# Re-timing of the start-up phase: input transposes, w_in scaling and splitting, and the staging loads of the first loop trips

A Trainium2 kernel in Tile, reviewed for correctness before it was run.

## The reference

~~~python
import jax, jax.numpy as jnp
from jax import lax
import numpy as np
D_MODEL = 1024
BATCH = 1
SEQ = 512
DEPTH = 1
DEC_BATCH = 1
DEC_SEQ = 1024
PAST_LEN = 128
CONV_W = D_MODEL // 2
POOL_W = D_MODEL // 2
N_POOL_GROUPS = 4
POOL_GC = POOL_W // N_POOL_GROUPS
POOL_WINDOWS = (2, 4, 8, 16)
KERNEL_SIZE = 31
IN_COLS = 2 * CONV_W + POOL_W
N_EXPERTS = 16
CAPACITY_FACTOR = 2
D_EXPERT = 2 * D_MODEL
PLE_DIM = 256
EPS = 1e-6
kernel_name = "hybrid_conv_pool_ec_encoder"
def rmsnorm(x, g):
    xf = x.astype(jnp.float32)
    y = xf * lax.rsqrt(jnp.mean(xf * xf, axis=-1, keepdims=True) + EPS)
    return (y * g.astype(jnp.float32)).astype(x.dtype)
def layernorm(x, g, b):
    xf = x.astype(jnp.float32)
    mu = jnp.mean(xf, axis=-1, keepdims=True)
    var = jnp.mean(jnp.square(xf - mu), axis=-1, keepdims=True)
    y = (xf - mu) * lax.rsqrt(var + EPS)
    return (y * g.astype(jnp.float32) + b.astype(jnp.float32)).astype(x.dtype)
def conv_module(za, zg, conv_k, conv_b, ln_g, ln_b):
    u = za * jax.nn.sigmoid(zg)
    pad = KERNEL_SIZE // 2
    u = lax.conv_general_dilated(u, conv_k.astype(u.dtype), window_strides=(1,),
                                 padding=[(pad, pad)],
                                 dimension_numbers=("NWC", "WIO", "NWC"),
                                 feature_group_count=CONV_W)
    u = u + conv_b
    u = layernorm(u, ln_g, ln_b)
    return jax.nn.silu(u)
def centred_mean_minus_self(u, w):
    L = u.shape[1]
    uf = u.astype(jnp.float32)
    c = jnp.cumsum(uf, axis=1)
    c = jnp.concatenate([jnp.zeros_like(c[:, :1]), c], axis=1)
    t = jnp.arange(L)
    lo = jnp.maximum(t - w // 2, 0)
    hi = jnp.minimum(t + w // 2 - 1, L - 1)
    s = jnp.take(c, hi + 1, axis=1) - jnp.take(c, lo, axis=1)
    cnt = (hi - lo + 1).astype(jnp.float32)[None, :, None]
    return (s / cnt - uf).astype(u.dtype)
def pool_module(zp, pool_w, pool_scale):
    B, L, _ = zp.shape
    zg = zp.reshape(B, L, N_POOL_GROUPS, POOL_GC)
    pooled = jnp.stack([centred_mean_minus_self(zg[:, :, g], POOL_WINDOWS[g])
                        for g in range(N_POOL_GROUPS)], axis=2)
    y = jnp.einsum("blgc,gcd->blgd", pooled, pool_w) * pool_scale
    return y.reshape(B, L, POOL_W)
def expert_choice_moe(h, w_router, w_gate, w_up, w_down):
    B, L, D = h.shape
    n_tok = B * L
    t = h.reshape(n_tok, D)
    probs = jax.nn.softmax((t @ w_router).astype(jnp.float32), axis=-1)
    cap = CAPACITY_FACTOR * n_tok // N_EXPERTS
    gates, idx = lax.top_k(probs.T, cap)
    xe = jnp.take(t, idx, axis=0)
    a = jnp.einsum("ecd,edf->ecf", xe, w_gate)
    b = jnp.einsum("ecd,edf->ecf", xe, w_up)
    ye = jnp.einsum("ecf,efd->ecd", jax.nn.silu(a) * b, w_down)
    ye = ye * gates[..., None].astype(ye.dtype)
    out = jnp.zeros_like(t).at[idx.reshape(-1)].add(ye.reshape(-1, D))
    return out.reshape(B, L, D)
def run_trunk(x, p, norm1_g, w_in, conv_k, conv_b, conv_ln_g, conv_ln_b, pool_w, pool_scale,
              w_out, norm2_g, w_router, w_gate, w_up, w_down, w_ple, w_pg, b_pg, final_g):
    for i in range(DEPTH):
        h = rmsnorm(x, norm1_g[i])
        z = h @ w_in[i]
        za = z[..., :CONV_W]
        zg = z[..., CONV_W:2 * CONV_W]
        zp = z[..., 2 * CONV_W:]
        yc = conv_module(za, zg, conv_k[i], conv_b[i], conv_ln_g[i], conv_ln_b[i])
        yp = pool_module(zp, pool_w[i], pool_scale[i])
        x = x + jnp.concatenate([yc, yp], axis=-1) @ w_out[i]
        x = x + expert_choice_moe(rmsnorm(x, norm2_g[i]), w_router[i], w_gate[i], w_up[i], w_down[i])
        gate = jax.nn.sigmoid(x @ w_pg[i] + b_pg[i])
        x = x + gate * (p[i] @ w_ple[i])
    return rmsnorm(x, final_g)
def setup_inputs(seed: int = 0) -> dict:
    key = jax.random.key(seed)
    ks = jax.random.split(key, 24)
    f = jnp.float32
    nrm = lambda k, shape, scale: jax.random.normal(k, shape, f) * scale
    return {
        "x_prompt": nrm(ks[0], (BATCH, SEQ, D_MODEL), 1.0),
        "x_sample": nrm(ks[1], (DEC_BATCH, DEC_SEQ, D_MODEL), 1.0),
        "p_prompt": nrm(ks[2], (DEPTH, BATCH, SEQ, PLE_DIM), 1.0),
        "p_sample": nrm(ks[3], (DEPTH, DEC_BATCH, DEC_SEQ, PLE_DIM), 1.0),
        "norm1_g": 1.0 + nrm(ks[4], (DEPTH, D_MODEL), 0.02),
        "w_in": nrm(ks[5], (DEPTH, D_MODEL, IN_COLS), D_MODEL ** -0.5),
        "conv_k": nrm(ks[6], (DEPTH, KERNEL_SIZE, 1, CONV_W), KERNEL_SIZE ** -0.5),
        "conv_b": nrm(ks[7], (DEPTH, CONV_W), 0.02),
        "conv_ln_g": 1.0 + nrm(ks[8], (DEPTH, CONV_W), 0.02),
        "conv_ln_b": nrm(ks[9], (DEPTH, CONV_W), 0.02),
        "pool_w": nrm(ks[10], (DEPTH, N_POOL_GROUPS, POOL_GC, POOL_GC), POOL_GC ** -0.5),
        "pool_scale": 1.0 + nrm(ks[11], (DEPTH, N_POOL_GROUPS, POOL_GC), 0.1),
        "w_out": nrm(ks[12], (DEPTH, D_MODEL, D_MODEL), D_MODEL ** -0.5),
        "norm2_g": 1.0 + nrm(ks[13], (DEPTH, D_MODEL), 0.02),
        "w_router": nrm(ks[14], (DEPTH, D_MODEL, N_EXPERTS), D_MODEL ** -0.5),
        "w_gate": nrm(ks[15], (DEPTH, N_EXPERTS, D_MODEL, D_EXPERT), D_MODEL ** -0.5),
        "w_up": nrm(ks[16], (DEPTH, N_EXPERTS, D_MODEL, D_EXPERT), D_MODEL ** -0.5),
        "w_down": nrm(ks[17], (DEPTH, N_EXPERTS, D_EXPERT, D_MODEL), D_EXPERT ** -0.5),
        "w_ple": nrm(ks[18], (DEPTH, PLE_DIM, D_MODEL), PLE_DIM ** -0.5),
        "w_pg": nrm(ks[19], (DEPTH, D_MODEL, D_MODEL), D_MODEL ** -0.5),
        "b_pg": nrm(ks[20], (DEPTH, D_MODEL), 0.02),
        "final_g": 1.0 + nrm(ks[21], (D_MODEL,), 0.02),
    }
def reference(x_prompt, x_sample, p_prompt, p_sample, norm1_g, w_in, conv_k, conv_b, conv_ln_g,
              conv_ln_b, pool_w, pool_scale, w_out, norm2_g, w_router, w_gate, w_up, w_down,
              w_ple, w_pg, b_pg, final_g):
    y_prompt = run_trunk(x_prompt, p_prompt, norm1_g, w_in, conv_k, conv_b, conv_ln_g, conv_ln_b,
                         pool_w, pool_scale, w_out, norm2_g, w_router, w_gate, w_up, w_down,
                         w_ple, w_pg, b_pg, final_g)
    y_sample = run_trunk(x_sample, p_sample, norm1_g, w_in, conv_k, conv_b, conv_ln_g, conv_ln_b,
                         pool_w, pool_scale, w_out, norm2_g, w_router, w_gate, w_up, w_down,
                         w_ple, w_pg, b_pg, final_g)
    return (y_prompt, y_sample)
_drawn_inputs = setup_inputs
def setup_inputs(seed=0):
    import zlib
    import numpy as np
    out = dict(_drawn_inputs(seed))
    spreads = {}
    factors = {'norm1_g': 3.583,
     'conv_b': 3.83,
     'conv_ln_g': 5.438,
     'conv_ln_b': 6.709,
     'norm2_g': 4.704,
     'b_pg': 200.0,
     'final_g': 20.769}
    for name, (base, spread) in spreads.items():
        noise = np.random.default_rng([zlib.crc32(name.encode()), seed]).standard_normal(out[name].shape)
        drawn = base * np.exp(spread * noise) if base else spread * noise
        out[name] = __import__('jax').numpy.asarray(drawn.astype(out[name].dtype))
    for name, factor in factors.items():
        out[name] = (out[name] * factor).astype(out[name].dtype)
    return out
~~~

## The kernel before

This version passed the check below.

Parts that the change does not touch are left out, as marked.

~~~python
from contextlib import ExitStack
import concourse.bass as bass
from concourse import mybir
from concourse._compat import with_exitstack
F32 = mybir.dt.float32
F32R = mybir.dt.float32r
BF16 = mybir.dt.bfloat16
I32 = mybir.dt.int32
U32 = mybir.dt.uint32
AF = mybir.ActivationFunctionType
OP = mybir.AluOpType
AX = mybir.AxisListType
PSUM = bass.MemoryType.PSUM
SBUF = bass.MemoryType.SB
P = 128
D = 1024
KD = D // P
LP, LS = 512, 1024
T = LP + LS
CW = 512
KS = 31
NE = 16
FE = 2048
KF = FE // P
CP, CS = 64, 128
PLE = 256
EPS = 1e-6
NQ4 = 4
KP = 4 * NQ4
@with_exitstack
def encoder(ctx: ExitStack, tc, xp, xs_, pp, ps_, norm1_g, w_in, conv_k, conv_b, ln_g, ln_b, pool_w,
# ... lines 32 to 51 left out
    def lpool(name, bufs, st=None):
        return (st or lft).enter_context(tc.tile_pool(name=name, bufs=bufs, side="left"))
    def rpool(name, bufs, st=None):
        return (st or rgt).enter_context(tc.tile_pool(name=name, bufs=bufs, side="right"))
    const = rpool("const", 1)
    small = rpool("small", 4)
    ident = const.tile([P, P], F32, name="ident")
    anti_s = const.tile([P, P], F32, name="anti_s")
    anti_p = const.tile([P, P], F32, name="anti_p")
    icnt = const.tile([P, 2, 4, 8], F32, name="icnt")
    nc.gpsimd.memset(icnt, 1.0)
    for g in range(4):
        h = 1 << g
        for i in range(h):
            nc.gpsimd.memset(icnt[:, 0, g, i:i + 1], 1.0 / (i + h))
        for i in range(h - 1):
            nc.gpsimd.memset(icnt[:, 1, g, i:i + 1], 1.0 / (2 * h - 1 - i))
    vT = const.tile([P, 32], F32, name="vT")
    kT = const.tile([P, 4, 32], F32, name="kT")
    g1T, g2T, cbT = vT[:, 0:8], vT[:, 8:16], vT[:, 16:20]
    lgT, lbT, psT = vT[:, 20:24], vT[:, 24:28], vT[:, 28:32]
    wr = const.tile([P, KD, NE], F32, name="wr")
    sel = const.tile([P, NE], F32, name="sel")
    idx_s = const.tile([P, NE], I32, name="idx_s")
    idx_p = const.tile([P, NE], I32, name="idx_p")
    idx_pp = const.tile([P, NE // 2], I32, name="idx_pp")
    gt_s = const.tile([P, NE], F32, name="gt_s")
    gt_p = const.tile([P, NE], F32, name="gt_p")
# ... lines 80 to 83 left out
    BLK = [LP, LP + 512, 0]
    OUT0 = [LP, LP + 496, 0]
    OUTN = [496, 528, 512]
    ROW = [LP + i * P for i in range(8)] + [i * P for i in range(4)]
    LN = [(0, 2), (2, 1), (3, 2), (5, 2), (7, 1), (8, 2), (10, 2)]
    ps_stack = ExitStack()
    ctx.enter_context(ps_stack)
    ps_z = ps_stack.enter_context(tc.tile_pool(name="psZ", bufs=5, space=PSUM))
    ps_ab = ExitStack()
    ctx.enter_context(ps_ab)
    ps_a = ps_ab.enter_context(tc.tile_pool(name="psA", bufs=1, space=PSUM))
    ps_m = ps_ab.enter_context(tc.tile_pool(name="psM", bufs=1, space=PSUM))
# ... lines 96 to 108 left out
    jp = a1.tile([P, P], I32, name="jp")
    nc.gpsimd.iota(jp, pattern=[[1, P]], base=0, channel_multiplier=-1)
    nc.vector.tensor_scalar(ident, jp, 0.0, None, op0=OP.is_equal)
    def newton(v, y, n, eng):
        t = small.tile([P, 4], F32, name="nw_t")[:, :n]
        for _ in range(3):
            if n == 1 and eng is nc.vector:
                eng.scalar_tensor_tensor(t, y, v, y, op0=OP.mult, op1=OP.mult)
            else:
# ... lines 118 to 121 left out
    def seed(v, n):
        si = small.tile([P, 4], F32, name="nw_i")[:, :n]
        y = small.tile([P, 4], F32, name="nw_y")[:, :n]
        nc.vector.tensor_scalar(si.bitcast(I32), v.bitcast(I32), 1, None, op0=OP.logical_shift_right)
        nc.vector.tensor_scalar(y.bitcast(I32), si.bitcast(I32), -1.0, float(0x5F3759DF), op0=OP.mult, op1=OP.add)
        return y
    XR, SSQ, RS = {}, {}, {}
    def x_load(t):
        if t in (2, 3):
            if t == 2:
                XR["23"] = gp.tile([P, 2, D], F32, name="u4", bufs=1)
            XR[t] = XR["23"][:, t - 2, :]
        else:
            XR[t] = stg.tile([P, D], F32, name="st")
        nc.sync.dma_start(XR[t], xrow(ROW[t], P))
    def x_sq(t, w):
        if t % w == 0:
            SSQ["x"] = small.tile([P, 4], F32, name="xsq")
        junk = a1.tile([P, D], BF16, name="junk")
        nc.scalar.activation(junk, XR[t], AF.Square, accum_out=SSQ["x"][:, t % w:t % w + 1])
    def x_rs(t, w, eng=nc.vector):
        v = SSQ.pop("x")[:, :w]
        nc.vector.tensor_scalar(v, v, 1.0 / D, EPS, op0=OP.mult, op1=OP.add)
        y = seed(v, w)
        newton(v, y, w, eng)
        for i in range(w):
            RS[t + i] = y[:, i:i + 1]
    def x_scale(t):
        if t < 4:
            nc.vector.tensor_scalar(XR[t], XR[t], RS.pop(t), None, op0=OP.mult)
        else:
            nc.scalar.activation(XR[t], XR[t], AF.Copy, scale=RS.pop(t))
    xTh, xTl = {}, {}
    def x_T(t):
        x = XR.pop(t)
        h, i = divmod(t, 2)
        if i == 0:
            xTh[h] = xTp.tile([P, KD, 256], F32R, name="xTh")
            xTl[h] = xTp.tile([P, KD, 256], F32R, name="xTl")
        for q in range(2):
            pt = ps_z.tile([P, 4, P], F32, name="pz")
            for k in range(4):
                d = 4 * q + k
                nc.tensor.transpose(pt[:, k, :], x[:, d * P:(d + 1) * P], ident)
            oh = xTh[h][:, 4 * q:4 * q + 4, i * P:(i + 1) * P]
            nc.scalar.activation(oh, pt, AF.Copy)
            nc.vector.tensor_sub(xTl[h][:, 4 * q:4 * q + 4, i * P:(i + 1) * P], pt, oh.bitcast(F32))
    WI, WRAW = {}, {}
    def wi_load(n):
        c, j = divmod(n, 3)
        if n % 4 < 2:
            WRAW[n] = lnp.tile([P, KD, P], F32, name=("lb", "sq")[n % 4])
        else:
            WRAW[n] = stg.tile([P, KD, P], F32, name="st")
        f = (4 + c, c, 8 + c)[j]
        nc.sync.dma_start(WRAW[n], w_in[0, :, f * P:(f + 1) * P].rearrange("(k p) n -> p k n", p=P))
    def wi_mul(n):
        nc.vector.tensor_mul(WRAW[n], WRAW[n], g1T[:, :, None].to_broadcast([P, KD, P]))
    def wi_hi(n):
        c, j = divmod(n, 3)
        if j == 0:
            WI[c] = (wbig.tile([P, KD, 3 * P], F32R, name="wb"), wbig.tile([P, KD, 3 * P], F32R, name="wb"))
        nc.scalar.activation(WI[c][0][:, :, j * P:(j + 1) * P], WRAW[n], AF.Copy)
    def wi_lo(n):
        c, j = divmod(n, 3)
        w = slice(j * P, (j + 1) * P)
        nc.vector.tensor_sub(WI[c][1][:, :, w], WRAW.pop(n), WI[c][0][:, :, w].bitcast(F32))
    x_load(0)
    vraw = a1.tile([32, P], F32, name="vraw")
    nc.sync.dma_start(vraw[:8, :], norm1_g[0].rearrange("(r c) -> r c", c=P))
    x_load(1)
    wi_load(0)
    wi_load(1)
    x_load(2)
    x_load(3)
    wi_load(2)
    wi_load(3)
    vraw2 = a1.tile([24, P], F32, name="vraw2")
    kraw = a1.tile([KS, CW], F32, name="pl")
    for src, r, n in ((norm2_g[0], 0, 8), (conv_b[0], 8, 4), (ln_g[0], 12, 4), (ln_b[0], 16, 4),
                      (pool_scale[0].rearrange("g c -> (g c)"), 20, 4)):
        nc.sync.dma_start(vraw2[r:r + n, :], src.rearrange("(r c) -> r c", c=P))
    nc.sync.dma_start(kraw, conv_k[0, :, 0, :])
    pw = gp.tile([P, 544], F32, name="ws")[:, :512].rearrange("p (g d) -> p g d", g=4)
    nc.sync.dma_start(pw, pool_w[0].rearrange("g c d -> c g d"))
    nc.sync.dma_start(wr, w_router[0].rearrange("(k p) e -> p k e", p=P))
    pv = ps_m.tile([P, 512], F32, name="pm")
    nc.tensor.transpose(pv[:, 0:8], vraw[:8, :], ident[:8, :8])
    nc.vector.tensor_copy(g1T, pv[:, 0:8])
    def params():
        pv = ps_m.tile([P, 512], F32, name="pm")
        nc.tensor.transpose(pv[:, 0:24], vraw2, ident[:24, :24])
        for c in range(4):
            nc.tensor.transpose(pv[:, 32 + 32 * c:32 + 32 * c + KS], kraw[:, c * P:(c + 1) * P], ident[:KS, :KS])
        nc.vector.tensor_copy(vT[:, 8:32], pv[:, 0:24])
        nc.vector.tensor_copy(kT[:, :, 0:KS], pv[:, 32:160].rearrange("p (c k) -> p c k", c=4)[:, :, 0:KS])
    x_sq(0, 2)
    x_sq(1, 2)
    x_rs(0, 2)
    x_scale(0)
    x_scale(1)
    wi_mul(0)
    x_T(0)
    wi_hi(0)
    wi_lo(0)
    x_T(1)
    x_sq(2, 2)
    x_sq(3, 2)
    wi_load(4)
    wi_mul(1)
    x_rs(2, 2, nc.gpsimd)
    wi_hi(1)
    wi_lo(1)
    wi_load(5)
    wi_mul(2)
    wi_hi(2)
    wi_lo(2)
    wi_load(6)
    x_scale(2)
    x_scale(3)
    diag = a1.tile([P, 4, 4, NQ4, 32], F32, name="diag")
    pwh = a1.tile([P, 4, P], F32R, name="pwh")
    pwl = a1.tile([P, 4, P], F32R, name="pwl")
    KS4 = {}
    def kshift():
        pk = ps_m.tile([P, 512], F32, name="pm")
        for j in range(4):
            for sh in range(4):
                nc.tensor.matmul(pk[32 * sh:32 * sh + 32, 16 * j:16 * j + 16].rearrange("p (c q) -> p c q", c=4),
                                 ident[:, 32 * j:32 * j + 32], kT[:, :, sh:sh + 4 * NQ4 - 3:4], start=True, stop=True,
                                 skip_group_check=True)
        t = KS4["t"] = yo.tile([P, 528], F32, name="yc")
        nc.vector.tensor_copy(t[:, 0:64], pk[:, 0:64])
        nc.vector.tensor_reduce(t[:, 64:96], ident.rearrange("p (j c) -> p c j", j=4), axis=AX.X, op=OP.add)
    def diags():
        t = KS4.pop("t")
        nc.vector.tensor_mul(diag.rearrange("p j c q d -> p (j c q) d"), t[:, None, 64:96].to_broadcast([P, 64, 32]),
                             t[:, 0:64, None].to_broadcast([P, 64, 32]))
    def consts2():
        nc.scalar.activation(pwh, pw, AF.Copy)
        nc.vector.tensor_sub(pwl, pw, pwh.bitcast(F32))
    def consts3():
        jq = a1.tile([P, P], I32, name="jp")
        nc.gpsimd.iota(jq, pattern=[[1, P]], base=0, channel_multiplier=1)
        jr = a1.tile([P, P], F32, name="vraw")
        nc.vector.tensor_scalar(anti_s, jq, 127.0, None, op0=OP.is_equal)
        nc.vector.tensor_scalar(anti_p, jq, 63.0, None, op0=OP.is_equal)
        nc.vector.tensor_scalar(jr, jq, 191.0, None, op0=OP.is_equal)
        nc.vector.tensor_add(anti_p, anti_p, jr)
        nc.vector.tensor_reduce(sel, ident.rearrange("p (j c) -> p c j", j=4)[:, 0:NE, :], axis=AX.X, op=OP.add)
        for k in range(KD):
            nc.vector.tensor_scalar(wr[:, k, :], wr[:, k, :], g2T[:, k:k + 1], None, op0=OP.mult)
    uhalo = a1.tile([P, 4, 31], F32, name="uhalo")
    zhalo = a1.tile([P, 4, 24], F32, name="zhalo")
    UOFF = [15, 31, 15]
    ZOFF = [8, 24, 8]
    U, Z, PZ = {}, {}, {}
    def z_mm(b, c, h, mid, job, it):
        hh = 2 * b + h
        pz = ps_z.tile([P, 2, 256], F32, name="pz")
        wh, wl = WI[c]
        for j in (0, 1, 2):
            if j:
                ln_at(it, "sab"[j])
            if j in mid:
                mid[j]()
            if j == 2:
                pq = ps_z.tile([P, 2, 256], F32, name="pz")
                if job:
                    taps_pe(*job)
            out = pz[:, j, :] if j < 2 else pq[:, 0, :]
            w = slice(j * P, (j + 1) * P)
            for k in range(KD):
                mm3(out, wh[:, k, w], wl[:, k, w], xTh[hh][:, k, :], xTl[hh][:, k, :], k == 0, k == KD - 1)
        PZ[b, c, h] = (pz, pq)
    def z_out(b, c, h):
        if h == 0:
            U[b, c] = up.tile([P, 560], F32, name="u")
            Z[b, c] = zpp.tile([P, 544], F32, name="z")
            if b in (0, 2):
                nc.vector.memset(U[b, c][:, 0:15], 0.0)
                nc.vector.memset(Z[b, c][:, 0:8], 0.0)
            else:
                nc.vector.tensor_copy(U[b, c][:, 0:31], uhalo[:, c, :])
                nc.vector.tensor_copy(Z[b, c][:, 0:24], zhalo[:, c, :])
            if b:
                nc.vector.memset(U[b, c][:, UOFF[b] + 512:UOFF[b] + 527], 0.0)
                nc.vector.memset(Z[b, c][:, ZOFF[b] + 512:ZOFF[b] + 520], 0.0)
        pz, pq = PZ.pop((b, c, h))
        sg = gp.tile([P, 256], F32, name="sg")
        nc.scalar.activation(sg, pz[:, 0, :], AF.Sigmoid)
        nc.vector.tensor_mul(U[b, c][:, UOFF[b] + h * 256:UOFF[b] + (h + 1) * 256], pz[:, 1, :], sg)
        nc.scalar.activation(Z[b, c][:, ZOFF[b] + h * 256:ZOFF[b] + (h + 1) * 256], pq[:, 0, :], AF.Copy)
        if h == 1:
            w = UOFF[b] + (527 if b else 512)
            nc.sync.dma_start(u_d[4 * b + c, :, :w], U[b, c][:, :w])
        if b == 0 and h == 1:
            nc.scalar.activation(uhalo[:, c, :], U[b, c][:, 15 + 481:15 + 512], AF.Copy)
            nc.scalar.activation(zhalo[:, c, :], Z[b, c][:, 8 + 488:8 + 512], AF.Copy)
    PT, ACC, PL, U4 = {}, {}, {}, {}
    CUT_V = (KP, KP + 7, KP + 11, KS)
    def cut(n, bank, room):
        m = min(n, 512)
        return [(0, bank[:, :m])] + ([(m, room[:, :n - m])] if m < n else [])
    def u_shift(b, c):
        w = min(OUTN[b], 512) + KP - 4
        U4[b, c] = gp.tile([P, 4, 524], F32, name="u4", bufs=1)
# ... lines 329 to 331 left out
    def taps_pe(b, c):
        u = U4.pop((b, c))
        m = min(OUTN[b], 512)
        pt = PT[b, c] = ps_z.tile([P, 512], F32, name="pz")
# ... lines 336 to 339 left out
    def taps_out(b, c):
        m = min(OUTN[b], 512)
        pt = PT[b, c]
        yc = PT[b, c] = yo.tile([P, 528], F32, name="yc")
        nc.scalar.activation(yc[:, :m], pt[:, :m], AF.Identity, bias=cbT[:, c:c + 1])
    def taps(b, c, part):
        n = OUTN[b]
        u, acc = U[b, c], ACC[b, c]
        for s in range(CUT_V[part], CUT_V[part + 1]):
            if s == KP:
                nc.vector.tensor_scalar(acc[:, :n], u[:, s:s + n], kT[:, c, s:s + 1], None, op0=OP.mult)
            else:
                nc.vector.scalar_tensor_tensor(acc[:, :n], u[:, s:s + n], kT[:, c, s:s + 1], acc[:, :n],
                                               op0=OP.mult, op1=OP.add)
        if part == 1 and n > 512:
            for s in range(KP):
                nc.vector.scalar_tensor_tensor(acc[:, 512:n], u[:, s + 512:s + n], kT[:, c, s:s + 1], acc[:, 512:n],
                                               op0=OP.mult, op1=OP.add)
    def conv0(b, c):
# ... lines 359 to 363 left out
        for j in range(c + 1):
            m -= 1 << j
            s2 = gp.tile([P, 544], F32, name="ws")
            nc.gpsimd.tensor_add(s2[:, :m], s[:, 0:m], s[:, (1 << j):(1 << j) + m])
            s = s2
        ACC[b, c] = ps_a.tile([P, 1024], F32, name="acc")
        taps(b, c, 0)
        o = 8 - hf
        pl = a1.tile([P, 528], F32, name="pl")
        nc.vector.scalar_tensor_tensor(pl[:, :n], s[:, o:o + n], 1.0 / w, z[:, 8:8 + n],
                                       op0=OP.mult, op1=OP.subtract)
        if b != 1:
            e = small.tile([P, 8], F32, name="edge")
            nc.vector.tensor_mul(e[:, :hf], s[:, o:o + hf], icnt[:, 0, c, :hf])
            nc.vector.tensor_sub(pl[:, :hf], e[:, :hf], z[:, 8:8 + hf])
        if b != 0 and hf > 1:
            e = small.tile([P, 8], F32, name="edge")
# ... lines 381 to 384 left out
    def conv1(b, c):
        n = OUTN[b]
        pl = PL[b, c]
        plh = a1.tile([P, 528], F32R, name="plh")
        pll = a1.tile([P, 528], F32R, name="pll")
# ... lines 390 to 405 left out
    def pool_mm(b, c, room=None):
        plh, pll = PL.pop((b, c))
        yq = gp.tile([P, 544], F32, name="ws")
        n = OUTN[b]
        pm = ps_m.tile([P, 512], F32, name="pm")
# ... lines 411 to 417 left out
    def ln_steps(q):
        t0, nt = LN[q]
        r0, n = ROW[t0], nt * P
        lb = lnp.tile([P, 4, 256], F32, name="lb")
# ... lines 422 to 424 left out
        xn = lnp.tile([P, 1024], F32, name="sq")
        st = small.tile([P, 2, 8], F32, name="ln_st")
        for t in range(nt):
            px = ps_z.tile([P, 512], F32, name="pz")
# ... lines 429 to 435 left out
        v = small.tile([P, 2], F32, name="ln_v")[:, :nt]
        nc.vector.tensor_scalar(v, st[:, :nt, 1], EPS, None, op0=OP.add)
        r = seed(v, nt)
        newton(v, r, nt, nc.gpsimd)
        nb = small.tile([P, 2], F32, name="ln_nb")[:, :nt]
        nc.gpsimd.tensor_mul(nb, st[:, :nt, 0], r)
        nc.gpsimd.tensor_scalar(nb, nb, -1.0, 0.0, op0=OP.mult, op1=OP.add)
        yield
        for t in range(nt):
# ... lines 445 to 447 left out
        po = [ps_z.tile([P, 2, 256], F32, name="pz") for _ in range(2)]
# ... lines 449 to 462 left out
    YR = {}
    def y_load(h):
        r0 = ROW[2 * h]
        YR[h] = [stg.tile([P, 4, 256], F32, name="st") for _ in range(2)]
        for j, t in enumerate(YR[h]):
            nc.sync.dma_start(t, yT_d[4 * j:4 * j + 4, :, r0:r0 + 256].rearrange("k p t -> p k t"))
    def y_prep(h):
        xTh[6 + h] = xTp.tile([P, KD, 256], F32R, name="xTh")
        xTl[6 + h] = xTp.tile([P, KD, 256], F32R, name="xTl")
# ... lines 472 to 475 left out
    WO, WOR = {}, {}
    def wo_load(k):
        WOR[k] = stg.tile([P, D], F32, name="st")
        nc.sync.dma_start(WOR[k], w_out[0, k * P:(k + 1) * P, :])
    def wo_split(k):
        if k % 3 == 0:
            WO[k // 3] = (wbig.tile([P, 3, D], F32R, name="wb"), wbig.tile([P, 3, D], F32R, name="wb"))
# ... lines 483 to 486 left out
    LATER = (4, 5, 6, 7, 10, 11)
    X, O, HT, LG, PR, RR = {}, {}, {}, {}, {}, {}
# ... lines 489 to 496 left out
    def w_mm(i, n, part):
        h, tt = divmod(i, 2)
        yh, yl = xTh[6 + h], xTl[6 + h]
        if part == 0:
            O[i, n] = ps_z.tile([P, 512], F32, name="pz")
# ... lines 502 to 512 left out
    def x1_sq(i, c=slice(0, D)):
        if i not in SSQ:
            SSQ[i] = small.tile([P, 2], F32, name="ssq")
# ... lines 516 to 518 left out
    def x1_rs(i):
        v = small.tile([P, 1], F32, name="rr_v")
# ... lines 521 to 524 left out
        y = seed(v, 1)
        newton(v, y, 1, nc.vector if i == 11 else nc.gpsimd)
        r = small.tile([P, 1], F32, name="rr")
        nc.gpsimd.tensor_copy(r, y)
        RR[i] = r
    def x1_T(i, n):
        if n == 0:
            HT[i] = htp.tile([P, KD, P], F32, name="x1T")
        pt = ps_t.tile([P, 4, P], F32, name="pt")
# ... lines 534 to 541 left out
    def route(i):
        ht = HT.pop(i)
        if not LG:
            LG["t"] = ps_s.tile([P, 512], F32, name="sm")
# ... lines 546 to 557 left out
    def softmax(i):
        pl, r = LG.pop(i), RR[i]
        nm = small.tile([P, 1], F32, name="nm")
        nc.vector.tensor_reduce(nm, pl, axis=AX.X, op=OP.max, negate=True)
        nc.vector.tensor_mul(nm, nm, r)
        pr = prb[:, i % 2, 32:48] if i in LATER else small.tile([P, NE], F32, name="pr")
        sm = small.tile([P, 1], F32, name="sum")
# ... lines 565 to 568 left out
    def probs_T(i):
        pr = PR.pop(i)
        pt = ps_t.tile([P, 512], F32, name="pt")
# ... lines 572 to 591 left out
    SA = {}
    def merge_T(key, f):
        pt = ps_t.tile([P, 512], F32, name="pt")
        for v in range(2):
            nc.tensor.transpose(pt[:, v * 48:(v + 1) * 48], f[:, v, :], ident[:48, :48])
        SA[key] = small.tile([P, 2, 48], F32, name="mrg")
        nc.vector.tensor_copy(SA[key], pt[:, :96].rearrange("p (v n) -> p v n", v=2))
    def merge(key, split, anti, gt, ix):
        sa = SA.pop(key)
        pr = ps_t.tile([P, 512], F32, name="pt")
# ... lines 602 to 604 left out
        m = small.tile([P, NE], F32, name="mrm")
        d = small.tile([P, NE], F32, name="mrd")
# ... lines 607 to 612 left out
    XG = {}
    def gather(e, parts="sp"):
        if e >= NE:
            return
        for g, ix in (("s", idx_s[:, e:e + 1]), ("p", idx_pp[:, e // 2:e // 2 + 1])):
            if g in parts and (g == "s" or e % 2 == 0):
                XG[e, g] = xep.tile([P, D], F32, name="xg_" + g)
                nc.gpsimd.indirect_dma_start(out=XG[e, g], out_offset=None, in_=h2_d[g],
                                             in_offset=bass.IndirectOffsetOnAxis(ap=ix, axis=0))
    def pair_idx():
        nc.vector.tensor_copy(idx_pp[:CP, :], idx_p[:CP, 0::2])
        nc.vector.tensor_copy(idx_pp[CP:, :], idx_p[CP:, 1::2])
    XT = {}
    XW = CP + CS + CP
    def own(e):
        return (0, CP, 0) if e % 2 == 0 else (CP, 0, CS)
    def turn(e, q, psum):
        if e >= NE:
            return
        if q == 0:
            if e % 2 == 0:
                XT[e] = (xep.tile([P, KD, 2, XW], F32R, name="xTe"), xep.tile([P, KD, XW], BF16, name="xTb"))
# ... lines 635 to 651 left out
        if e == 0:
            nc.gpsimd.tensor_copy(o, xh)
        else:
            nc.scalar.activation(o, xh, AF.Copy)
        if q == 3:
            XG.pop((e, "s"))
            XG.pop((e, "p"), None)
            gather(e + 1)
    def turn0(q):
        turn(0, q, lambda: ps_t.tile([P, 512], F32, name="pt").rearrange("p (j c) -> p j c", j=2))
    YL, YP = [20, 22], [23]
    LN_AT = {}
    lns = [ln_steps(q) for q in range(len(LN))]
    for q, steps in enumerate(((48, 46, 49, 53, 55, 56),
                               (77, 58, 63, 68, 74, 76),
                               (80, 80, 79, 81, 87, 84),
                               (89, 91, 91, 95))):
        for w in steps:
            LN_AT.setdefault((w // 4, "sabe"[w % 4]), []).append(lns[q])
    def ln_at(it, w):
        for g in LN_AT.get((it, w), []):
            next(g)
    for it in range(24):
        b, r = divmod(it, 8)
        c, h = divmod(r, 2)
        if it >= 1:
            z_out((it - 1) // 8, (it - 1) % 8 // 2, (it - 1) % 2)
        if it >= 4 and it % 2 == 0:
            conv2((it - 4) // 8, (it - 4) % 8 // 2)
        ln_at(it, "s")
        if b < 2:
            t0 = 4 * (b + 1)
            if r == 1:
                x_load(t0)
                x_load(t0 + 1)
                if it == 1:
                    wi_load(10)
            if r in (2, 4):
                x_sq(t0 + 2 * (r // 4), 4)
                x_sq(t0 + 2 * (r // 4) + 1, 4)
            if r in (6, 7):
                x_scale(t0 + 2 * (r - 6))
                x_scale(t0 + 2 * (r - 6) + 1)
        if it in YL:
            y_load(YL.index(it))
        if it in YP:
            y_prep(YP.index(it))
        if 16 <= it <= 16 + 4 and (it - 16) % 2 == 0:
            for k in range(3 * (it - 16) // 2, min(KD, 3 * (it - 16) // 2 + 3)):
                wo_load(k)
        if 18 <= it <= 18 + 4 and (it - 18) % 2 == 0:
            for k in range(3 * (it - 18) // 2, min(KD, 3 * (it - 18) // 2 + 3)):
                wo_split(k)
        m, part = divmod(it - 2, 2)
        job = (m // 4, m % 4)
        mid = {}
        if it == 0:
            mid[2] = lambda: (x_T(2), x_T(3))
        elif r == 0:
            mid[2] = lambda: (x_T(4 * b + 2), x_T(4 * b + 3))
        elif r == 7 and b < 2:
            mid[2] = lambda: (x_T(t0), x_T(t0 + 1))
        pj = ((m - 1) // 4, (m - 1) % 4)
        if it >= 2 and part == 0:
            mid[1] = lambda: u_shift(*job)
        z_mm(b, c, h, mid, job if it >= 3 and part == 1 else None, it)
        if it >= 4 and part == 0:
            conv_out(*pj)
        if it >= 2 and part == 0:
            conv0(*job)
        if it >= 3 and part == 1:
            if b < 2 and r == 5:
                x_rs(4 * b + 4, 4)
            conv1(*job)
        if it >= 4 and part == 0:
            pool_mm(*pj, PZ[b, c, h][1][:, 1, 16:32])
        if it < 2:
            for n in ((3, 4, 5, 6), (7, 8))[it]:
                wi_mul(n)
                wi_hi(n)
                wi_lo(n)
                if it == 0 and n < 6:
                    wi_load(n + 4)
                elif n == 7:
                    wi_load(11)
        for n in {1: (9, 10), 2: (11,)}.get(it, ()):
            wi_mul(n)
        for n in {2: (9, 10), 3: (11,)}.get(it, ()):
            wi_hi(n)
            wi_lo(n)
        if b < 2 and r == 3:
            x_load(4 * b + 6)
            x_load(4 * b + 7)
        if it == 0:
            params()
        if it == 1:
            kshift()
            diags()
            consts2()
        if it == 9:
            consts3()
        ln_at(it, "e")
    rawp = hlp = hlp2 = None
    units = []
    for e in range(NE):
        for hf in range(2):
            units.append((w_gate[0, e, :, hf * D:(hf + 1) * D], "g", e, hf))
            units.append((w_up[0, e, :, hf * D:(hf + 1) * D], "u", e, hf))
        for hf in range(2):
            if e < NE - 1:
                units.append((w_down[0, e, hf * D:(hf + 1) * D, :], "d", e, hf))
            else:
                units.append((w_down[0, e, :, hf * 512:(hf + 1) * 512], "d", e, hf))
    units.append((w_pg[0], "p", NE, 0))
    NU = len(units)
    QS = [(u, q) for u in range(NU) for q in range(4)]
    NQ = len(QS)
    RAW, HL = {}, {}
    def load(u, pieces=range(4)):
        if u >= NU:
            return
        down = units[u][1:3] == ("d", NE - 1)
        if 0 in pieces:
            RAW[u] = rawp.tile([P, KF, 512] if down else [P, KD, D], F32, name="raw")
# ... lines 776 to 780 left out
    def split_hi(qi):
# ... lines 782 to 785 left out
        if units[u][1] in "gu":
            src = raw[:, :, q * 256:(q + 1) * 256]
            shape = [P, KD, 256]
        elif units[u][1:3] == ("d", NE - 1):
            src = raw[:, 4 * q:4 * q + 4, :]
            shape = [P, 4, 512]
# ... lines 792 to 794 left out
        h = hlp.tile(shape, F32R, name="wh")
        nc.scalar.activation(h, src, AF.Copy)
        HL[qi] = (h, src, shape)
    def split_lo(qi):
# ... lines 799 to 802 left out
        l = hlp2.tile(shape, BF16, name="wl")
# ... lines 804 to 810 left out
    def ple_load():
# ... lines 812 to 814 left out
        WPL["r"] = pep.tile([P, 2, D], F32, name="wp")
        nc.sync.dma_start(WPL["r"], w_ple[0].rearrange("(k p) n -> p k n", p=P))
        WPL["p"] = xep.tile([P, 12, PLE], F32, name="xTe")
        nc.sync.dma_start(WPL["p"][:, 0:4, :], pp[0, 0].rearrange("(t p) c -> p t c", p=P))
        nc.sync.dma_start(WPL["p"][:, 4:12, :], ps_[0, 0].rearrange("(t p) c -> p t c", p=P))
    def ple_split():
        WPL["h"] = pep.tile([P, 2, D], F32R, name="wph")
        WPL["l"] = pep.tile([P, 2, D], F32R, name="wpl")
        nc.scalar.activation(WPL["h"], WPL["r"], AF.Copy)
        nc.gpsimd.tensor_sub(WPL["l"], WPL["r"], WPL["h"].bitcast(F32))
        WPL["o"] = pep.tile([P, 2, D], F32, name="wp")
    def ple_T(i):
        pt = ps_t.tile([P, 4, P], F32, name="pt")
        for k in range(2):
            nc.tensor.transpose(pt[:, k, :], WPL["p"][:, i, k * P:(k + 1) * P], ident)
        ph = pep.tile([P, 2, P], F32R, name="ph", bufs=3)
        pl = pep.tile([P, 2, P], F32R, name="pl", bufs=3)
        nc.scalar.activation(ph, pt[:, 0:2, :], AF.Copy)
        px = WPL["p"][:, i, :].rearrange("p (k t) -> p k t", k=2)
        nc.scalar.activation(px, pt[:, 0:2, :], AF.Copy)
        nc.gpsimd.tensor_sub(pl, px, ph.bitcast(F32))
        PT2[i] = (ph, pl)
    def ple_mm(i, n):
        ph, pl = PT2[i]
        c = slice(n * 512, (n + 1) * 512)
        o = PT2[i, n] = ps_z.tile([P, 512], F32, name="pz")
# ... lines 841 to 849 left out
    AT = {}
# ... lines 851 to 853 left out
    def open_b():
# ... lines 855 to 857 left out
        ps_t = ps_ab.enter_context(tc.tile_pool(name="psT", bufs=2, space=PSUM))
        ps_s = ps_ab.enter_context(tc.tile_pool(name="psS", bufs=1, space=PSUM))
# ... lines 860 to 864 left out
        prb = tkp.tile([P, 2, 48], F32, name="prb")
        prS = tkp.tile([48, 512], F32, name="prS")
        prP = tkp.tile([48, 256], F32, name="prP")
        nc.gpsimd.memset(prb, 0.0)
        nc.gpsimd.memset(prS, 0.0)
        nc.gpsimd.memset(prP, 0.0)
    LISTS = []
    def list_add(name):
        pr, cap = (prS, CS) if name == "s" else (prP, CP)
        f = tkp.tile([48, 2, P], F32, name="f" + name)
        ind = tkp.tile([48, P], U32, name="i" + name)
        LISTS.append((topk_steps(pr, f, ind, cap), name))
        FL[name] = f
    FL = {}
    credit = [0.0]
    def topk(budget, seg):
        credit[0] = credit[0] + budget if LISTS else 0.0
        while credit[0] > 0 and LISTS:
            g, name = LISTS[0]
            cost = next(g, None)
# ... lines 885 to 903 left out
    OB = 14
    for i in range(12):
# ... lines 906 to 926 left out
        if i == 7:
            at(a + 7, list_add, "s")
        elif i == 11:
            at(a + 8, list_add, "p")
    for g, f, a in ((-1, conv_out, (2, 2)), (-1, u_shift, (2, 3)), (4, taps_pe, (2, 3)), (0, conv0, (2, 3)), (5, pool_mm, (2, 2)),
# ... lines 932 to 951 left out
    rows += [wbig.tile([P, 3, D], F32, name="wb") for _ in range(2)]
# ... lines 953 to 955 left out
    while seg < 72 or LISTS or seg <= max(AT, default=0):
        if 0 <= seg < 48:
            w_mm(seg // 4, seg % 4 // 2, seg % 2)
        elif 48 <= seg < 72:
            ple_mm(*divmod(seg - 48, 2))
        for f, a in AT.pop(seg, []):
# ... lines 962 to 974 left out
    def t_split(i, q, pt):
        if xtp is None:
            if "x" not in XTT:
                XTT["x"] = (xep.tile([P, 2, 2, 4, P], F32R, name="xTe"), xep.tile([P, 2, 4, P], BF16, name="xTb"))
            XTT[i, q] = h, l, b = XTT["x"][0][:, i, 0], XTT["x"][0][:, i, 1], XTT["x"][1][:, i]
        else:
            XTT[i, q] = h, l, b = (xtp.tile([P, 4, P], F32R, name="x2h"), xtp.tile([P, 4, P], F32R, name="x2l"),
                                   xtp.tile([P, 4, P], BF16, name="x2b"))
# ... lines 983 to 988 left out
    with ExitStack() as sc:
# ... lines 990 to 992 left out
        ps_g = sc.enter_context(tc.tile_pool(name="psG", bufs=2, space=PSUM))
        ps_d = sc.enter_context(tc.tile_pool(name="psD", bufs=1, space=PSUM))
        hT = None
        sil = None
        S = Pp = None
        def gu_mm(e, qi):
            h, l = HL.pop(qi)
            xT, xb = XT[e]
            pg = ps_g.tile([P, 2, 512], F32, name="pg")
# ... lines 1002 to 1011 left out
        WL = []
        def h_cols(e):
            return (128, 0) if e % 2 == 0 else (0, 128)
        def down_mm(e, hf, q, qi):
            nonlocal S, Pp
            h, l = HL.pop(qi)
            if hf == 0 and q == 0:
                S = ps_d.tile([P, 2, 512], F32, name="S")
                Pp = ps_d.tile([P, 2, 512], F32, name="Pp")
# ... lines 1021 to 1027 left out
            for i in range(nk):
                k = k0 + i
                t = hT[0][:, k, :]
                for x, out, first in ((t[:, hs:hs + CS], S, True), (t[:, 256:], S, False), (t[:, hp:hp + P], Pp, True)):
                    for n in cs:
                        nc.tensor.matmul(out[:, n, :], x, rhs(h, i, n), start=(k == 0 and first),
                                         stop=(out is Pp and k == KF - 1))
            WL.append((k0, l))
            if q == 3:
# ... lines 1037 to 1049 left out
        LA = 3
        def gu_out(kind, e, hf, q, pg, between):
            nonlocal hT, sil
            f0 = 8 * hf + 2 * q
            t = ev.tile([P, 2, 192], F32, name="t")
            nc.scalar.activation(t, pg[:, :, 192:384], AF.Copy)
            nc.vector.tensor_add(t, pg[:, :, 0:192], t)
            sg = ev.tile([P, 2, 192], F32, name="sg")
            if kind == "g":
                between()
                if q == 0:
                    sil = ev1.tile([P, KD, 192], F32, name="sil")
                nc.scalar.activation(sg, t, AF.Sigmoid)
                nc.vector.tensor_mul(sil[:, 2 * q:2 * q + 2, :], t, sg)
            else:
                if hf == 0 and q == 0:
                    hT = (hep.tile([P, KF, 384], F32R, name="hT"), hep.tile([P, KF, 192], BF16, name="hTb"))
                nc.vector.tensor_mul(sg, t, sil[:, 2 * q:2 * q + 2, :])
                last = hf == 1 and q == 3
                if not last:
                    between()
                hh = hT[0][:, f0:f0 + 2, :]
                _, so, po = own(e)
# ... lines 1073 to 1077 left out
                if last:
                    between()
        YT = []
        def down_out(e, hf, q, between):
            between()
            if q < 3 or hf == 0 and e < NE - 1:
                return
            if hf == 0 or e < NE - 1:
                YE[0] = ev1.tile([P, D], F32, name="ye_s")
                YE[1] = ev1.tile([CP, D], F32, name="ye_p")
# ... lines 1088 to 1090 left out
            for n in cs:
                t = ev1.tile([CP, 512], F32, name="yt")
# ... lines 1093 to 1096 left out
            for g, src, ix in (("s", YE[0], idx_s[:, e:e + 1]), ("p", YE[1], idx_p[:CP, e:e + 1])):
                nc.gpsimd.indirect_dma_start(out=acc_d[g], out_offset=bass.IndirectOffsetOnAxis(ap=ix, axis=0),
                                             in_=src[:, c], in_offset=None, element_offset=c.start,
                                             compute_op=OP.add)
        YE = {}
        late = None
        for qi in range(NQ - 4):
            u, q = QS[qi]
            _, kind, e, hf = units[u]
            nxt = None
            between = lambda: (split_hi(qi + LA), split_lo(qi + LA - 1)) if qi < NQ - 5 else None
            if kind == "d" and hf == 0 and q == 0:
                late(between)
                late = None
            if kind in "gu":
                pg = gu_mm(e, qi)
                nxt = lambda f, a=(kind, e, hf, q, pg): gu_out(*a, f)
            elif kind == "d":
                if qi == NQ - 5:
                    pt = ps_g.tile([P, 2, 512], F32, name="pg")
# ... lines 1117 to 1120 left out
                down_mm(e, hf, q, qi)
                nxt = lambda f, a=(e, hf, q): down_out(*a, f)
            if late:
                late(between)
            elif not (kind == "d" and hf == 0 and q == 0):
                between()
            late = nxt
            if qi == NQ - 6:
                rx = rawp.tile([P, KF, 512], F32, name="raw")
                for i in range(2):
                    x2_load(i, slice(0, 512))
            if kind == "d" and 1 <= 4 * hf + q <= 4:
                turn(e + 1, 4 * hf + q - 1, lambda: ps_g.tile([P, 2, 512], F32, name="pg"))
        late(lambda: None)
        split_lo(NQ - 3)
        for qi in (NQ - 2, NQ - 1):
# ... lines 1137 to 1139 left out
    with ExitStack() as sd:
# ... lines 1141 to 1144 left out
        ps_o = sd.enter_context(tc.tile_pool(name="psO2", bufs=4, space=PSUM))
        ps_t = sd.enter_context(tc.tile_pool(name="psT3", bufs=4, space=PSUM))
        PL, DONE, O = {}, [], {}
# ... lines 1148 to 1150 left out
        def p_load(i):
            if i < 12:
                PL[i] = rows.tile([P, D], F32, name="pl2")
                nc.sync.dma_start(PL[i], ple_d[ROW[i]:ROW[i] + P, :])
        def t_turn(i, qs):
            if i < 12:
                for q in qs:
                    pt = ps_t.tile([P, 4, P], F32, name="pt3")
                    t_T(i, q, pt)
                    t_split(i, q, pt)
        def t_mm(i, n, c, ks):
            if ks[0] == 0:
                O[i, n] = ps_o.tile([P, 512], F32, name="po2")[:, :c.stop - c.start]
# ... lines 1164 to 1179 left out
        bpg = cst.tile([P, D], F32, name="bpg")
        fg = cst.tile([P, D], F32, name="fg")
# ... lines 1182 to 1190 left out
        for i in range(12):
# ... lines 1192 to 1195 left out
            ssq = small.tile([P, 3], F32, name="ssq2")
            for n in range(len(cuts) - 1):
# ... lines 1198 to 1203 left out
                g = tmp.tile([P, 512], F32, name="g")[:, :m]
# ... lines 1205 to 1209 left out
                if i == 11:
                    nc.gpsimd.tensor_mul(x2[:, c], x2[:, c], fg[:, c])
                if DONE and n == 2 * (i == 11):
                    t_out(*DONE.pop())
            v = small.tile([P, 1], F32, name="ssq")
            nc.vector.tensor_reduce(v, ssq[:, :len(cuts) - 1], axis=AX.X, op=OP.add)
            nc.vector.tensor_scalar(v, v, 1.0 / D, EPS, op0=OP.mult, op1=OP.add)
            r = seed(v, 1)
            newton(v, r, 1, nc.gpsimd if i < 11 else nc.vector)
            if i < 11:
                DONE.append((i, x2, r))
                if i == 10:
                    nc.gpsimd.tensor_mul(x2, x2, fg)
            else:
                nc.scalar.activation(x2[:, 0:512], x2[:, 0:512], AF.Copy, scale=r)
# ... lines 1225 to 1227 left out
_INS = ["x_prompt", "x_sample", "p_prompt", "p_sample", "norm1_g", "w_in", "conv_k", "conv_b", "conv_ln_g",
        "conv_ln_b", "pool_w", "pool_scale", "w_out", "norm2_g", "w_router", "w_gate", "w_up", "w_down",
        "w_ple", "w_pg", "b_pg", "final_g"]
_OUTS = [((1, LP, D), "float32"), ((1, LS, D), "float32")]
def kernel(**inputs):
# ... lines 1233 to 1239 left out
    for name in _INS:
        a = _np.ascontiguousarray(inputs[name])
        arrays[f"in_{name}_dram"] = a
        args.append(nc.dram_tensor(f"in_{name}_dram", a.shape, _mybir.dt.from_np(a.dtype), kind="ExternalInput").ap())
    for i, (shape, dtype) in enumerate(_OUTS):
        dt = _mybir.dt.from_np(_np.dtype(dtype))
        args.append(nc.dram_tensor(f"out_{i}_dram", shape, dt, kind="ExternalOutput").ap())
# ... lines 1247 to 1251 left out
~~~

## The change

The edit smooths the start of the kernel, where the first `z_mm` waits for normalised inputs and for split slices of `w_in`. It moves `wi_mul(1)` between the two halves of `x_T(0)`, puts the second pair's Newton steps on the vector engine, and places `x_T(2)` and `x_T(3)` half-way through the last accumulation of trip 0. The remaining `w_in` slices are split over trips 0 to 5, at most two per trip, instead of being bunched into the first trips. Each slice's successor load is issued as soon as its raw tile has been consumed.

~~~diff
--- before.py
+++ after.py
@@ -151,9 +151,9 @@
             nc.vector.tensor_scalar(XR[t], XR[t], RS.pop(t), None, op0=OP.mult)
         else:
             nc.scalar.activation(XR[t], XR[t], AF.Copy, scale=RS.pop(t))
     xTh, xTl = {}, {}
-    def x_T(t):
+    def x_T(t, between=None):
         x = XR.pop(t)
         h, i = divmod(t, 2)
         if i == 0:
             xTh[h] = xTp.tile([P, KD, 256], F32R, name="xTh")
@@ -165,8 +165,10 @@
                 nc.tensor.transpose(pt[:, k, :], x[:, d * P:(d + 1) * P], ident)
             oh = xTh[h][:, 4 * q:4 * q + 4, i * P:(i + 1) * P]
             nc.scalar.activation(oh, pt, AF.Copy)
             nc.vector.tensor_sub(xTl[h][:, 4 * q:4 * q + 4, i * P:(i + 1) * P], pt, oh.bitcast(F32))
+            if q == 0 and between:
+                between()
     WI, WRAW = {}, {}
     def wi_load(n):
         c, j = divmod(n, 3)
         if n % 4 < 2:
@@ -220,22 +222,21 @@
     x_rs(0, 2)
     x_scale(0)
     x_scale(1)
     wi_mul(0)
-    x_T(0)
+    x_T(0, lambda: wi_mul(1))
     wi_hi(0)
     wi_lo(0)
     x_T(1)
+    wi_hi(1)
     x_sq(2, 2)
     x_sq(3, 2)
     wi_load(4)
-    wi_mul(1)
-    x_rs(2, 2, nc.gpsimd)
-    wi_hi(1)
+    wi_mul(2)
     wi_lo(1)
     wi_load(5)
-    wi_mul(2)
     wi_hi(2)
+    x_rs(2, 2)
     wi_lo(2)
     wi_load(6)
     x_scale(2)
     x_scale(3)
@@ -291,8 +292,10 @@
                     taps_pe(*job)
             out = pz[:, j, :] if j < 2 else pq[:, 0, :]
             w = slice(j * P, (j + 1) * P)
             for k in range(KD):
+                if (j, k) in mid:
+                    mid[j, k]()
                 mm3(out, wh[:, k, w], wl[:, k, w], xTh[hh][:, k, :], xTl[hh][:, k, :], k == 0, k == KD - 1)
         PZ[b, c, h] = (pz, pq)
     def z_out(b, c, h):
         if h == 0:
@@ -683,10 +686,8 @@
             t0 = 4 * (b + 1)
             if r == 1:
                 x_load(t0)
                 x_load(t0 + 1)
-                if it == 1:
-                    wi_load(10)
             if r in (2, 4):
                 x_sq(t0 + 2 * (r // 4), 4)
                 x_sq(t0 + 2 * (r // 4) + 1, 4)
             if r in (6, 7):
@@ -705,9 +706,9 @@
         m, part = divmod(it - 2, 2)
         job = (m // 4, m % 4)
         mid = {}
         if it == 0:
-            mid[2] = lambda: (x_T(2), x_T(3))
+            mid[2, 4] = lambda: (x_T(2), x_T(3))
         elif r == 0:
             mid[2] = lambda: (x_T(4 * b + 2), x_T(4 * b + 3))
         elif r == 7 and b < 2:
             mid[2] = lambda: (x_T(t0), x_T(t0 + 1))
@@ -724,22 +725,19 @@
                 x_rs(4 * b + 4, 4)
             conv1(*job)
         if it >= 4 and part == 0:
             pool_mm(*pj, PZ[b, c, h][1][:, 1, 16:32])
-        if it < 2:
-            for n in ((3, 4, 5, 6), (7, 8))[it]:
-                wi_mul(n)
-                wi_hi(n)
-                wi_lo(n)
-                if it == 0 and n < 6:
-                    wi_load(n + 4)
-                elif n == 7:
-                    wi_load(11)
-        for n in {1: (9, 10), 2: (11,)}.get(it, ()):
+        ns = {0: (3, 4), 1: (5, 6), 2: (7, 8), 3: (9,), 4: (10,), 5: (11,)}.get(it, ())
+        for n in ns[:1]:
             wi_mul(n)
-        for n in {2: (9, 10), 3: (11,)}.get(it, ()):
             wi_hi(n)
+        for n in ns[1:]:
+            wi_mul(n)
+            wi_hi(n)
+        for n in ns:
             wi_lo(n)
+            if n + 4 < 12 and n > 2:
+                wi_load(n + 4)
         if b < 2 and r == 3:
             x_load(4 * b + 6)
             x_load(4 * b + 7)
         if it == 0:
~~~

## The check

The check is the build for the chip, then a run in the instruction-level simulator with its race detector on. The run must end, and the outputs must be finite and agree with the reference within bounds. The ways it can end:

A. it passes
B. a data race: two accesses to the same memory (SBUF, PSUM or DRAM) that nothing orders, a PSUM bank conflict among them
C. a semaphore race: a wait that different increments can meet, or an increment or clear that is not ordered with a wait and can change what the wait sees
D. deadlock or hang: instructions wait on each other for ever, whether the build finds the cycle, the simulator stops, or the run times out
E. NaN or inf turns up in an output or on the way
F. wrong values: finite, but they differ from the reference by more than the check allows
G. a read of memory that was never written or still holds another tile's data, or an access out of bounds
H. the build refuses the kernel: no space, an operand or instruction that the hardware rules do not allow, or a check of the builder such as low-precision accumulation
I. the chip stops the program with an error

## The review, before the run

**Slots of tag `st` (least trust).** The first writes come in the order x0, x1, w2, w3, w6, w7, x4, x5, w10, w11, x6, x7, which is the same order as before. The buffer count is in a left-out line. It must be at least four, because x4 to x7 are all live until `x_rs(4, 4)`.

With four buffers, w6 and w7 take the slots of x0 and x1, and x4 and x5 take those of w2 and w3. Then w10 and w11 take those of w6 and w7, so x6 and x7 need w10 and w11 released.

Those releases have moved. `wi_lo(10)` is now traced in trip 4 and `wi_lo(11)` at the end of trip 5. `x_sq(6, 4)` and `x_sq(7, 4)` are traced at the top of trip 4, and `x_rs(4, 4)` in trip 5 before `wi_mul(11)`. If each engine ran strictly in trace order, this would be a cycle: `x_sq(7)` waits for the slot of w11, and `wi_hi(11)` stands behind `x_sq(7)` on ScalarE.

Tile may move other ready work ahead, so the question is whether the release chain really depends on x6 or x7.
- `wi_mul`, `wi_hi` and `wi_lo` of 10 and 11 need only their loads, `g1T` and the `WI[3]` tiles.
- The loads come after `wi_lo(6)` and `wi_lo(7)`.
- `WI[3]` is opened by `wi_hi(9)` in trip 3.
- None of them uses `junk`, `xsq`, a Newton tile or PSUM.

The dependency graph has no cycle, so the cost is lateness for x6 and x7. They are first transposed in trip 8.

**Loads and definitions of the slices.** Slices 0 to 6 are loaded in the preamble. `wi_load(n + 4)` after `wi_lo(n)` for n = 3 to 7 gives 7 to 11, each once. Slices 3,4 / 5,6 / 7,8 / 9 / 10 / 11 are split in trips 0 to 5. `WI[1]` is read from trip 2 and is complete after trip 1. `WI[2]` is read from trip 4 and is complete after trip 2. `WI[3]` is read from trip 6 and is complete after trip 5. Each j == 0 slice comes first in its group, so `WI[c]` exists before its later slices.

**Tags `lb` and `sq`.** The sequences w0, w4, w8 and w1, w5, w9 each load after the predecessor's `wi_lo`, so even one buffer suffices. The layer-norm steps reuse them around trip 11.

**Tag `wb`.** There are eight tiles before `WO`, as before, with the same first-write order. `wi_hi(4)` before `wi_lo(3)` touches another column range of a tile already open.

**PSUM in trip 0.** `mid[2, 4]` inserts sixteen transposes between k = 3 and k = 4 of `pq[:, 0, :]`. They go to other `pz` tiles, each a full bank. The Trainium skill's PSUM page limits the clearing of written-bits to the written bank and its quadrants, so the open sum survives. Five `pz` buffers hold `pz` and `pq` and leave three for the four `pt` tiles, which the copy and subtract free. `xTh[1]` is first read in trip 1.

**Inputs of the moved transposes.** `x_scale(2)` and `x_scale(3)` are traced before the loop. The `u4` tile behind them is freed in trip 0 and used again in trip 2.

**Dictionary keys.** Integer keys 1 and 2 and the tuple `(2, 4)` do not collide. Trip 0 no longer sets key 2, so the transposes run once. Other `x_T` calls keep `between=None`.

**Preamble.** `wi_mul(1)` precedes `wi_hi(1)`, and `wi_mul(2)` precedes `wi_hi(2)`. `x_sq(2)` and `x_sq(3)` precede `x_rs(2, 2)`. Its vector Newton branch with n = 2 is the one `x_rs(0, 2)` already uses.

**Numerics.** Products, splits and summation order are unchanged. Only the engine of one pair's Newton steps differs, and it stays fp32.

**Races.** All new accesses are to Tile-tracked tiles, and no DRAM path changes.

Chances: A 87, B 2, C 1, D 5, E 1, F 2, G 1, H 1, I 0.

Forecast: A.

## The result

The version deadlocked.

~~~text
DeadlockException: Deadlock detected!
Tile st_757 (needed by I-758, InstDMACopy from kernel.py::136) is waiting for a slot of tag 'st' (without tag= or offset=, a tile's tag is its name) of pool 'stg' (bufs=4); all of that tag's slots are held by st_416, st_418, st_504, st_640.
If the tiles on a line above must be live at the same time, raise bufs= for their tag or give some of them another tag.
  line 1245, in kernel: with _tile.TileContext(nc) as tc:
~~~

## The repair

A later version passed the same check. Against the failing version:

~~~diff
--- before.py
+++ after.py
@@ -175,19 +175,19 @@
             WRAW[n] = lnp.tile([P, KD, P], F32, name=("lb", "sq")[n % 4])
         else:
             WRAW[n] = stg.tile([P, KD, P], F32, name="st")
         f = (4 + c, c, 8 + c)[j]
         nc.sync.dma_start(WRAW[n], w_in[0, :, f * P:(f + 1) * P].rearrange("(k p) n -> p k n", p=P))
     def wi_mul(n):
         nc.vector.tensor_mul(WRAW[n], WRAW[n], g1T[:, :, None].to_broadcast([P, KD, P]))
     def wi_hi(n):
         c, j = divmod(n, 3)
-        if j == 0:
+        if c not in WI:
             WI[c] = (wbig.tile([P, KD, 3 * P], F32R, name="wb"), wbig.tile([P, KD, 3 * P], F32R, name="wb"))
         nc.scalar.activation(WI[c][0][:, :, j * P:(j + 1) * P], WRAW[n], AF.Copy)
     def wi_lo(n):
         c, j = divmod(n, 3)
         w = slice(j * P, (j + 1) * P)
         nc.vector.tensor_sub(WI[c][1][:, :, w], WRAW.pop(n), WI[c][0][:, :, w].bitcast(F32))
     x_load(0)
     vraw = a1.tile([32, P], F32, name="vraw")
     nc.sync.dma_start(vraw[:8, :], norm1_g[0].rearrange("(r c) -> r c", c=P))
@@ -720,28 +720,28 @@
             conv_out(*pj)
         if it >= 2 and part == 0:
             conv0(*job)
         if it >= 3 and part == 1:
             if b < 2 and r == 5:
                 x_rs(4 * b + 4, 4)
             conv1(*job)
         if it >= 4 and part == 0:
             pool_mm(*pj, PZ[b, c, h][1][:, 1, 16:32])
-        ns = {0: (3, 4), 1: (5, 6), 2: (7, 8), 3: (9,), 4: (10,), 5: (11,)}.get(it, ())
+        ns = {0: (3, 4), 1: (5, 6), 2: (7, 10), 3: (11, 8), 4: (9,)}.get(it, ())
         for n in ns[:1]:
             wi_mul(n)
             wi_hi(n)
         for n in ns[1:]:
             wi_mul(n)
             wi_hi(n)
         for n in ns:
             wi_lo(n)
-            if n + 4 < 12 and n > 2:
+            if n + 4 < 12:
                 wi_load(n + 4)
         if b < 2 and r == 3:
             x_load(4 * b + 6)
             x_load(4 * b + 7)
         if it == 0:
             params()
         if it == 1:
             kshift()
             diags()
~~~

## Which parts matter

Each of these was run through the same check:

- only the part of the repair at lines 184 to 184 (from `if j == 0:`) of the failing version: deadlocked, as before
- only the part of the repair at lines 738 to 738 (from `if n + 4 < 12 and n > 2:`) of the failing version: deadlocked, as before
- the repair without its part at lines 729 to 729 (from `ns = {0: (3, 4), 1: (5, 6), 2: (7, 8), 3: (9,), 4: (10,), 5: (11,)}.ge`) of the failing version: deadlocked, as before
- the repair without its part at lines 738 to 738 (from `if n + 4 < 12 and n > 2:`) of the failing version: passed the check

## Why

**Who waits.** The hunk header places `x_scale`'s first branch at line 151. Counting back, line 136 is `nc.sync.dma_start(XR[t], xrow(ROW[t], P))`, so the waiter is an `x_load`.

Tiles of tag `st` are first written in the order x0, x1, w2, w3, w6, w7, x4, x5, w10, w11, x6, x7. With `bufs=4`, the four tiles before x6 are x4, x5, w10 and w11.

The numbers fit. st_416 and st_418 are two apart, as two loads in a row must be. From x4's tile to w10's in trip 1 there are two loads (4), `pz` and `pq` (2), 24 calls of `mm3`, and then ten items. The ten are two `wi_mul`, two `wi_hi`, two `wb` tiles, two `wi_lo` and w9's tile and load. With three instructions per `mm3` (its body is left out) the sum is 88, and 504 − 416 = 88. The lone st_640 fits w11, loaded near the end of trip 2, so st_757 is x6.

**Code order.**
- x4 and x5 are loaded at the top of trip 1.
- w10 is loaded after `wi_lo(6)` in trip 1.
- w11 is loaded after `wi_lo(7)` in trip 2.
- x6, the waiter, is loaded at the end of trip 3.
- The last uses of the holders all come later: `wi_lo(10)` in trip 4, `wi_lo(11)` in trip 5, `x_T(4)` and `x_T(5)` in trip 7.

Before the change, slices 9 and 10 were split in trip 2 and slice 11 in trip 3. Two slots were therefore finished with before x6 asked.

**The cycle.** x4 and x5 cannot give way before x6 and x7 are loaded. Their scale comes from `x_rs(4, 4)`, which reads the squares of x6 and x7. Only w10 and w11 can, and their splits were moved behind the request by `ns = {0: (3, 4), 1: (5, 6), 2: (7, 8), 3: (9,), 4: (10,), 5: (11,)}.get(it, ())`.

In code order ScalarE meets `x_sq(6, 4)` and `x_sq(7, 4)` at the top of trip 4, before `wi_hi(10)` and `wi_hi(11)`. So x6 waits for w10's slot, that slot for `wi_lo(10)`, that for `wi_hi(10)`, and that stands behind `x_sq(6, 4)`, which needs x6.

**What is not settled.** The last link is one of engine order. No data dependency of `wi_mul`, `wi_hi` or `wi_lo` of 10 and 11 on x6 is visible. The scheduler reported w10 and w11 as still held. The evidence does not show why it did not bring these instructions forward, nor whether ScalarE's order is the link that stopped it.

**The repair.** The new table, `2: (7, 10), 3: (11, 8), 4: (9,)`, is what removes the fault. Slice 10 is split in trip 2 and slice 11 in trip 3, both before `x_load(6)`. Slices 8 and 9, which now go later, are in tags `lb` and `sq` and hold no `st` slot. `WI[2]` is complete after trip 3 and `WI[3]` after trip 4, before trips 4 and 6 read them. This cures the wait, with no buffer added.

The runs agree. Without the table the kernel still deadlocks, and with the table and line 184 alone it passes.

Line 184, `if c not in WI:`, supports the table. Slice 10 now precedes slice 9, so the old `if j == 0:` would leave `WI[3]` unmade when `wi_hi(10)` reads it. The table without that line was not run. Line 184 alone changes nothing, because slice 9 still comes first there.

Dropping `n > 2` has nothing to do with the fault. Every n in both tables is at least 3, and the repair passes without that part.

## On a chip

No harm can reach a chip from this version, because the exception is raised while the kernel is being built and no program comes out. If the same order were written by hand with semaphores, it would be the unsatisfiable set of waits that the Trainium skill's page "Debugging Trainium Hangs" lists as a cause of kernel hangs. That second part rests on the page and on the ScalarE order read from the code; no run shows it.

## The review in hindsight

The review named the right tag and the right four holders, and described the cycle given above through x7 and w11, then talked itself out of it and gave D a chance of 5. It wrote "If each engine ran strictly in trace order, this would be a cycle", and then "The dependency graph has no cycle, so the cost is lateness for x6 and x7."

The wrong step was to count on "Tile may move other ready work ahead" to bring `wi_hi(10)` in front of the blocked `x_sq(6, 4)`. Permission to reorder was assumed, and nothing in the code supported that.

Comparing code positions, together with what stands in front of each release on its engine, would have been the firmer test. The old version finished `wi_lo(10)` in trip 2 and `wi_lo(11)` in trip 3, ahead of `x_load(6)`. The new one finished them in trips 4 and 5. With the four slots that the review worked with, all four holders of `st` then had their last use behind the waiting load, and `x_sq(6, 4)`, which needs that load, stood in front of `wi_hi(10)` and `wi_hi(11)` on ScalarE. Without the pool's line the review had derived only a lower bound of four slots; the message shows that there were four.

The checks of `WI` completeness, the PSUM insertion in trip 0 and the dictionary keys agree with the code.

## What to carry to other kernels

When a change moves the last use of a tile, list the tag's first writes in code order and, for each one, ask whether enough earlier holders have their last use before it. If every slot's last use lies behind the waiting write, look at what stands in front of each releasing instruction on its engine. Where that is work that needs the waiting tile, and the engine issues its instructions in the order written (`tc.manual_schedule`), treat the order as a deadlock even if no data dependency closes the cycle, and do not count on the scheduler to bring the releasing work forward. Code position alone does not settle it: in the version that passed, `wo_load(2)` in trip 16 is also traced before the last uses of all four `st` tiles ahead of it, x10, x11 and the first two `w_out` tiles, but `x_T(10)` and `x_T(11)` later in that trip need nothing from it. When work must be spread out, delay the pieces whose tiles are in other tags and finish early those that share the scarce one, as the repair does with slices 8 and 9 against 10 and 11.
